# A change to a kernel

A Trainium2 kernel in Tile for eight cores. Each change is traced through the code before it is run; then its result is given, and at the end why.

## The inputs

From the reference program:

~~~python
D_MODEL = 1024
BATCH = 1
SEQ = 512
DEPTH = 2
GRID_W = 64
CTX_LEN = 256
HEAD_DIM = 64
N_HEADS_A = 8
N_KV_A = 2
N_HEADS_B = 8
N_HEADS_C = 8
N_KV_C = 2
MIX_WIDTH = HEAD_DIM * (N_HEADS_A + N_HEADS_B + N_HEADS_C)
Q_BLOCK = 128
NB_ROWS = 8
NB_COLS = 16
WINDOW = 128
ROPE_THETA = 10000.0
EPS = 1e-6
IN_SIZES = (
    N_HEADS_A * HEAD_DIM, N_KV_A * HEAD_DIM, N_KV_A * HEAD_DIM,
    N_HEADS_B * HEAD_DIM, N_HEADS_B * HEAD_DIM, N_HEADS_B * HEAD_DIM,
    N_HEADS_C * HEAD_DIM, N_KV_C * HEAD_DIM, N_KV_C * HEAD_DIM,
    MIX_WIDTH,
)
IN_WIDTH = sum(IN_SIZES)
kernel_name = "hybrid_parallel_groups_flow_backbone"
_drawn_inputs = setup_float32
def setup_float32(seed: int = 0) -> dict:
    key = jax.random.key(0)
    ks = jax.random.split(key, 14)
    f32 = jnp.float32
    n_rel = (2 * NB_ROWS - 1, 2 * NB_COLS - 1)
    return {
        "x": jax.random.normal(ks[0], (BATCH, SEQ, D_MODEL), f32),
        "c": jax.random.normal(ks[1], (BATCH, D_MODEL), f32),
        "ctx": jax.random.normal(ks[2], (BATCH, CTX_LEN, D_MODEL), f32),
        "c_ctx": jax.random.normal(ks[3], (D_MODEL,), f32),
        "norm_w": 1.0 + 0.05 * jax.random.normal(ks[4], (DEPTH, D_MODEL), f32),
        "ada_w": jax.random.normal(ks[5], (DEPTH, D_MODEL, 3 * D_MODEL), f32) * D_MODEL ** -0.5,
        "ada_b": 0.02 * jax.random.normal(ks[6], (DEPTH, 3 * D_MODEL), f32),
        "w_in": jax.random.normal(ks[7], (DEPTH, D_MODEL, IN_WIDTH), f32) * D_MODEL ** -0.5,
        "w_out": jax.random.normal(ks[8], (DEPTH, MIX_WIDTH, D_MODEL), f32) * MIX_WIDTH ** -0.5,
        "q_norm_a": 1.0 + 0.05 * jax.random.normal(ks[9], (DEPTH, HEAD_DIM), f32),
        "k_norm_a": 1.0 + 0.05 * jax.random.normal(ks[10], (DEPTH, HEAD_DIM), f32),
        "rpb_b": 0.1 * jax.random.normal(ks[11], (DEPTH, N_HEADS_B) + n_rel, f32),
        "sink_c": 0.5 * jax.random.normal(ks[12], (DEPTH, N_HEADS_C), f32),
        "final_norm_w": 1.0 + 0.05 * jax.random.normal(ks[13], (D_MODEL,), f32),
    }
def setup_float32(seed=0):
    import zlib
    import numpy as np
    out = dict(_drawn_inputs(seed))
    spreads = {}
    factors = {'norm_w': 2.723,
     'ada_b': 2.702,
     'q_norm_a': 8.0,
     'k_norm_a': 8.0,
     'rpb_b': 8.0,
     'sink_c': 64.0}
    for name, (base, spread) in spreads.items():
        noise = np.random.default_rng([zlib.crc32(name.encode()), seed]).standard_normal(out[name].shape)
        drawn = base * np.exp(spread * noise) if base else spread * noise
        out[name] = __import__('jax').numpy.asarray(drawn.astype(out[name].dtype))
    for name, factor in factors.items():
        out[name] = (out[name] * factor).astype(out[name].dtype)
    return out
def setup_inputs():
    return {k: jnp.asarray(v).astype(jnp.bfloat16) for k, v in setup_float32(0).items()}
~~~

## The kernel

This version passes the check below. Parts that the changes do not touch are left out, as marked.

~~~python
import numpy as np
from concourse import mybir
import concourse.bass as bass
A = mybir.AluOpType
F = mybir.ActivationFunctionType
X = mybir.AxisListType.X
bf = mybir.dt.bfloat16
f16 = mybir.dt.float16
f32 = mybir.dt.float32
CORES = ("core_a", "core_b", "hbm")
G8 = [list(range(8))]
NEG = -1.0e30
def input_shard_spec():
    return {
# ... lines 15 to 17 left out
        "ada_b": (None, CORES),
# ... lines 19 to 21 left out
def _consts():
# ... lines 23 to 27 left out
    win = np.full((64, 64), NEG, np.float32)
# ... lines 29 to 32 left out
    mt = np.tile(win.T, (2, 1))
# ... lines 34 to 39 left out
    S = np.concatenate([-sin, sin], 1).reshape(4, 128, 64).transpose(1, 0, 2)
# ... lines 41 to 45 left out
class Buf:
    def __init__(self, tag, bufs, make):
        self.tag, self.bufs, self.make, self.t = tag, bufs, make, None
    def __call__(self):
        if self.t is None:
            self.t = self.make()
        return self.t
def _buf(key):
    k = key[0] if isinstance(key, tuple) else key
    return k if isinstance(k, Buf) else None
class Plan:
    LAT = 200.0
# ... lines 58 to 67 stand in the diff
        deps = [set() for _ in range(n)]
        wr, rd = {}, {}
        for i, (eng, dur, fn, r, w, at) in enumerate(self.tasks):
            for k in r:
                deps[i] |= set(wr.get(k, ())[-1:])
                rd.setdefault(k, []).append(i)
            for k in w:
                deps[i] |= set(wr.get(k, ())[-1:]) | set(rd.get(k, ()))
                wr.setdefault(k, []).append(i)
                rd[k] = []
            deps[i].discard(i)
        succ = [[] for _ in range(n)]
        for i in range(n):
            for d in deps[i]:
                succ[d].append(i)
        def lat(a, b):
            ea, eb = self.tasks[a][0], self.tasks[b][0]
            return self.SAME[ea] if ea == eb else (0.0 if "X" in (ea, eb) else self.LAT)
        prio = [0.0] * n
        for i in reversed(range(n)):
            prio[i] = self.tasks[i][1] + max((lat(i, j) + prio[j] for j in succ[i]), default=0.0)
        users = {}
        bufs = [set() for _ in range(n)]
        for i, t in enumerate(self.tasks):
            for k in t[3] + t[4]:
                b = _buf(k)
                if b is not None:
                    bufs[i].add(b)
                    users.setdefault(b, []).append(i)
        for b in users:
            users[b] = sorted(set(users[b]))
# ... lines 99 to 107 stand in the diff
                    if len(q) >= b.bufs:
                        old = q[-b.bufs]
                        if any(u not in done for u in users[old]):
                            return None
                        t = max([t] + [done[u] + (self.LAT if self.tasks[u][0] != self.tasks[i][0] else 0.0) for u in users[old]])
            return t
        alloc = set()
# ... lines 115 to 121 stand in the diff
                    continue
                eng = self.tasks[i][0]
                st = e if eng == "X" else max(e, free.get(eng, 0.0))
                seen.append((st, i))
                key = (st, -prio[i], i)
                if best is None or key < best[0]:
                    best = (key, i, st)
            assert best is not None, "no task can start"
            _, i, st = best
            eng, dur = self.tasks[i][0:2]
            if eng != "X":
                st0, lim = st, st + min(0.6 * dur, 250.0)
                for st2, j in seen:
                    if self.tasks[j][0] == eng and st2 < lim and prio[j] - (st2 - st0) > prio[i] - (st - st0):
                        i, st = j, st2
            left.discard(i)
            start[i], done[i] = st, st + self.tasks[i][1]
            free[self.tasks[i][0]] = done[i]
            for b in bufs[i]:
# ... lines 141 to 157 stand in the diff
    nc = tc.nc
    eye, small_np, cs_np = _consts()
    d_eye = nc.inline_tensor(eye, name="c_eye")
    d_small = nc.inline_tensor(small_np.astype(mybir.dt.np(bf)), name="c_small")
    d_cs = nc.inline_tensor(cs_np, name="c_cs")
    pools = []
    def pool(**kw):
        p = tc.sbuf_pool(**kw)
        pools.append(p)
        return p.__enter__()
    cst = pool(name="cst", bufs=1)
    wrk = pool(name="wrk", bufs=2)
    pp = tc.psum_pool(name="ps", bufs=1)
    ps = pp.__enter__()
    def bank(tag, name, dt=f32, shape=None):
        return ps.tile(shape or [128, 512], dt, name=name, tag=tag, bufs=2)
    def one(name="one", dt=f32, shape=None):
        return bank("one", name, dt, shape)
    V, S, P, T, D = nc.vector, nc.scalar, nc.gpsimd, nc.tensor, nc.sync
    def after(inst, dep):
        tc.add_manual_dep(inst.ins, dep.ins.name, mybir.DependencyInfo(mybir.DependencyClass.Sync, mybir.DependencyReason.DATA), reason="order")
    dum = cst.tile([1, 2], f32, name="dum")
# ... lines 180 to 200 stand in the diff
    pid = D.partition_id()
    W = [cst.tile([128, 8, 768], bf, name=f"W{l}", tag=f"w{l}") for l in range(2)]
    kv = pid // 4
    def load_w(l, part):
        src = ins["w_in"][l].rearrange("(c p) n -> p c n", p=128)
        r64, g64 = pid * 64, kv * 64
        offs = [r64, r64 + 2304, r64 + 768, g64 + 512, g64 + 2816, r64 + 1280,
# ... lines 208 to 214 stand in the diff
    smallc = cst.tile([128, 512], bf, name="smallc")
    anti, mq, mtr = smallc[:, 0:128], smallc[:, 128:192], smallc[:, 192:256]
    tri = smallc[:, 256:512].rearrange("p (a b) -> p a b", a=2)
# ... lines 218 to 223 stand in the diff
    def loads_after_hx(dep):
        ds = [D.dma_start(out=smallc[:], in_=d_small[:])]
        ds += load_bias(0)
        ds += load_w(0, range(6, 12))
        ds.append(D.dma_start(out=snk[:], in_=ins["sink_c"][:, :].rearrange("l o -> o l").broadcast_to([128, 2])))
# ... lines 229 to 235 stand in the diff
            after(d, dep)
    HB = [[cst.tile([128, 14, 64], bf, name=f"HB{l}{q}", tag=("hb1" if q else f"hb0{l}")) for q in range(2)] for l in range(1)]
    BT = [cst.tile([128, 14, 64], bf, name=f"BT{l}") for l in range(2)]
    def load_bias(l):
        ds = []
        if l == 1:
            HB.append([cst.tile([128, 14, 64], bf, name=f"HB{l}{q}", tag=("hb1" if q else f"hb0{l}")) for q in range(2)])
        for q in range(2):
            for h in range(2):
                d0 = (1 - h) if q == 0 else h
                v = d_stg[l]
                src = bass.AP(v.tensor, v.offset + 31 * d0, [(1, 64), (31, 14), (1, 64)])
                ds.append(D.dma_start(out=HB[l][q][64 * h:64 * h + 64, :, :], in_=src))
        return ds
    def mask_q(l):
        P.tensor_tensor(HB[l][0][:], HB[l][0][:], mq.unsqueeze(1).broadcast_to([128, 14, 64]), A.add)
    def mask_t(l):
        P.tensor_tensor(BT[l][:], HB[l][1][:, ::-1, ::-1], mtr.unsqueeze(1).broadcast_to([128, 14, 64]), A.add)
    WO = [cst.tile([128, 3, 4, 1024], bf, name=f"WO{l}", tag=f"wo{l}") for l in range(2)]
    def load_wo(l):
        w = ins["w_out"][l]
        return [D.dma_start(out=WO[l][:, i], in_=w[512 * i:512 * i + 512, :].rearrange("(p d) n -> p d n", p=128)) for i in (1, 0, 2)]
    mhalf = cst.tile([128, 4], f32, name="mhalf")
    P.memset(mhalf[:], -0.5)
    onesb = cst.tile([128, 128], bf, name="onesb")
    P.memset(onesb[:], 1.0)
    epsc = cst.tile([128, 1], f32, name="epsc")
    P.memset(epsc[:], 1e-6)
# ... lines 264 to 270 stand in the diff
    idb = cst.tile([128, 128], bf, name="idb")
    idh = cst.tile([128, 128], f16, name="idh")
    nbT = cst.tile([128, 22], f32, name="nbT")
    modall = [cst.tile([128, 8, 3, 2], f32, name=f"modall{l}") for l in range(2)]
    sx = [cst.tile([128, 8, 2], f32, name=f"sx{l}") for l in range(2)]
    def mod_mm(l, pm):
        for j in range(3):
            for c in range(8):
                T.matmul(pm[:, 4 * j:4 * j + 4], lhsT=ada[l][:, c, 128 * j:128 * j + 128], rhs=ch[:, c, :], start=(c == 0), stop=(c == 7))
    def mod_sum(l, pm, m1, m2):
        pmv = pm[:, 0:12].rearrange("p (j e v) -> p j e v", j=3, e=2)
        V.tensor_tensor(m1[:], pmv[:, :, 0, :], nbT[:, 16 + 3 * l:19 + 3 * l].unsqueeze(2).broadcast_to([128, 3, 2]), A.add)
        return V.tensor_tensor(m2[:], pmv[:, :, 1, :], m1[:], A.add)
    def mod_scale(l):
        ma = modall[l][:].rearrange("p r j v -> p (r j) v")
        return V.scalar_tensor_tensor(sx[l][:], ma[:, 8:16, :], 1.0, nbT[:, 8 * l:8 * l + 8].unsqueeze(2).broadcast_to([128, 8, 2]), A.add, A.mult)
# ... lines 287 to 289 left out
    def rope_a(l):
        for q in range(2):
            P.tensor_tensor(CW[:, :, q, 0, :], cs[:, 0], wq32[:, l, q, :].unsqueeze(1).broadcast_to([128, 4, 64]), A.mult)
            for hf in range(2):
                a, b = 32 * hf, 32 - 32 * hf
                P.tensor_tensor(SW[:, :, q, 0, a:a + 32], cs[:, 1, :, a:a + 32], wq32[:, l, q, b:b + 32].unsqueeze(1).broadcast_to([128, 4, 32]), A.mult)
    XT = cst.tile([128, 8, 96], f32, name="XT")
    hTx = cst.tile([128, 8, 64], f16, name="hTx")
    hTc = cst.tile([128, 8, 32], f16, name="hTc")
# ... lines 299 to 307 left out
    RU = [cst.tile([128, 4, 96], f16, name=f"RU{h}") for h in range(3)]
# ... lines 309 to 319 left out
    def bc(ap, shape):
        return ap.broadcast_to(shape)
    def psum(tag, dt=f32, shape=None):
        return Buf(tag, 2, lambda: bank(tag, tag, dt, shape))
    def sbuf(tag, bufs, shape, dt):
        return Buf(tag, bufs, lambda: wrk.tile(shape, dt, name=tag, tag=tag, bufs=bufs))
    cx, xx = slice(64, 96), slice(0, 64)
    def h4(hf):
        return slice(4 * hf, 4 * hf + 4)
    def table(add, func, r, w):
        add("ACT", 1400, lambda: S.activation(dum[:, 0:1], dum[:, 1:2], func), r, w)
    def inv_rms(add, v, r):
        sl = (xx, cx)[v]
        n = sl.stop - sl.start
        pr = psum("one")
# ... lines 335 to 350 stand in the diff
        add("DVE", 85, lambda: V.scalar_tensor_tensor(cf[:], sg[:], 1.0, cc2[:], A.add, A.mult), ["sg", "cc2"], ["cf"])
        add("DVE", 77, lambda: V.tensor_scalar(cf2[:], cf[:], 0.5, 0.0, A.mult, A.add), ["cf"], ["cf2"])
        add("DVE", 77, lambda: V.tensor_copy(ch[:, :, 0:2].rearrange("p c v -> p v c"), cf2[:]), ["cf2"], ["ch0"])
        add("DVE", 85, lambda: V.tensor_tensor(ch[:, :, 2:4].rearrange("p c v -> p v c"), cf2[:], ch[:, :, 0:2].rearrange("p c v -> p v c"), A.subtract), ["ch0"], ["ch"])
        add("DVE", 135, lambda: V.tensor_copy(idb[:], idf[:]), ["idf"], ["idb"])
        pt = psum("one", bf, [128, 1024])
        add("PE", 20, lambda: T.transpose(pt()[:, 0:22], nb[0:22, :], idb[0:22, 0:22]), ["nb", "idb"], [pt])
        add("DVE", 88, lambda: V.tensor_copy(nbT[:], pt()[:, 0:22]), [pt], ["nbT"])
        pm = psum("one")
        m1, m2 = wrk.tile([128, 3, 2], f32, name="m1", bufs=1), cst.tile([128, 3, 2], f32, name="m2_0")
        add("PE", 620, lambda: mod_mm(0, pm()), ["ada", "ch"], [pm])
# ... lines 362 to 365 left out
        add("POOL", 60, send_mod, ["m2"], ["tm"])
        add("X", 3400, None, ["tm"], ["modall"])
        add("DVE", 85, lambda: mod_scale(0), ["modall"], ["sx"])
        px = [psum("st", bf, [128, 4, 96]) for _ in range(2)]
        for hf in range(2):
            def tr(hf=hf):
                for c in range(4):
                    T.transpose(px[hf]()[:, c, :], xl[:, 512 * hf + 128 * c:512 * hf + 128 * c + 128], idb[0:96, 0:96])
            add("PE", 330, tr, ["xl", "idb"], [px[hf]])
            add("ACT", 412, lambda hf=hf: S.activation(sqt[:, h4(hf), :], px[hf]()[:], F.Square, scale=1.0 / 32), [px[hf]], [("sq", hf)])
            add("DVE", 465, lambda hf=hf: V.tensor_copy(XT[:, h4(hf), :], px[hf]()[:]), [px[hf]], [("X", hf), (px[hf], "e")])
        for v in (1, 0):
            inv_rms(add, v, [("sq", 0), ("sq", 1)])
        ma = modall[0][:].rearrange("p r j v -> p (r j) v")
        tmp = sbuf("scr", 3, [128, 8, 96], f32)
        tmp2 = sbuf("scr", 3, [128, 8, 96], f32)
        xs = [("X", 0), ("X", 1)]
        add("DVE", 332, lambda: V.tensor_tensor(tmp()[:, :, cx], XT[:, :, cx], bc(rsb[:, cx].unsqueeze(1), [128, 8, 32]), A.mult), xs + [("rs", 1)], [(tmp, 1)])
        add("DVE", 602, lambda: V.tensor_tensor(tmp()[:, :, xx], XT[:, :, xx], bc(rsb[:, xx].unsqueeze(1), [128, 8, 64]), A.mult), xs + [("rs", 0)], [(tmp, 0)])
        add("DVE", 332, lambda: V.tensor_tensor(tmp2()[:, :, cx], tmp()[:, :, cx], bc(sx[0][:, :, 1:2], [128, 8, 32]), A.mult), [(tmp, 1), "sx"], [(tmp2, 1)])
        add("DVE", 335, lambda: V.tensor_tensor(hTc[:], tmp2()[:, :, cx], bc(ma[:, 0:8, 1:2], [128, 8, 32]), A.add), [(tmp2, 1)], ["hTc"])
        for c in range(8):
            if c < 4:
                add("ACT", 333, lambda c=c: S.activation(hTx[:, c, :], tmp()[:, c, xx], F.Identity, bias=ma[:, c, 0:1], scale=sx[0][:, c, 0:1]), [(tmp, 0), "sx"], [("hTx", c)])
            else:
                add("DVE", 223, lambda c=c: V.tensor_scalar(hTx[:, c, :], tmp()[:, c, xx], sx[0][:, c, 0:1], ma[:, c, 0:1], A.mult, A.add), [(tmp, 0), "sx"], [("hTx", c)])
        def send(i, dst, src):
            cc.remote_dma_broadcast_einops(dst[:], src[:], remote_sem=cc.sems[i], repeat="R p c t -> S p c R t")
            cc.wait_inc(cc.sems[i], 16, acquire=[dst[:]])
        hx = [("hTx", c) for c in range(8)]
        add("POOL", 60, lambda: send(1, HC, hTc), ["hTc"], ["HC"])
        add("POOL", 60, lambda: send(2, HX, hTx), hx + ["HC"], ["HX"])
        add("X", 4500, None, ["HC"], ["end"])
        add("X", 1500, None, ["HX"], ["end2"])
        table(add, F.Exp, [("sd", 0), ("sd", 1)] + hx[0:4], ["exp"])
        g = ["HX", "cs", "wqk"]
        add("POOL", 336, lambda: P.tensor_copy(wq32[:], wqk[:]), g, ["wq32"])
        add("POOL", 336, lambda: P.tensor_copy(CW[:, :, 0, 1, :], cs[:, 0]), g, ["CWc"])
        add("POOL", 336, lambda: P.tensor_copy(CW[:, :, 1, 1, :], CW[:, :, 0, 1, :]), g + ["CWc"], ["CWd"])
# ... lines 405 to 411 stand in the diff
        add = pl.add
        full = l == 0
        w = 96 if full else 64
        hx, vgw, late = (3200, 8500, 12000) if full else (3200, 0, 0)
        qk, sbs = {}, {}
        def project(t, p, a, cb=None):
            first = None
            for c in range(8):
                m = T.matmul(p()[:, 0:384], lhsT=ht(t, c), rhs=W[l][:, c, a:a + 384], start=(c == 0), stop=(c == 7))
                first = first or m
            if cb:
                cb(first)
# ... lines 424 to 439 left out
        def qk_post(j, nq):
# ... lines 441 to 447 left out
            add("ACT", 180 + 64 * nq, lambda: S.activation(sq()[:, :, q0:2, :], sb()[:, :, q0:2, 0, :], F.Square, scale=0.125), both, [sq])
            def red():
                V.tensor_reduce(ss()[:, :, q0:2], sq()[:, :, q0:2, :], axis=X, op=A.add)
                V.tensor_scalar(ss()[:, :, q0:2], ss()[:, :, q0:2], 1e-6, 0.0, A.add, A.add)
            add("DVE", 270 + 133 * nq, red, [sq], [ss])
            add("POOL", 300 + 330 * nq, lambda: P.tensor_tensor(rs()[:, :, q0:2], ss()[:, :, q0:2], mhalf[:, 0:2 * nq].rearrange("p (t q) -> p t q", t=2), A.pow), [ss], [rs])
            if t0 < 4:
                m2 = sbuf("rm2", 2, [128, 2, 2, 2, 64], f32)
                def swap():
                    for hf in range(2):
                        a, b = 32 * hf, 32 - 32 * hf
                        P.tensor_tensor(m2()[:].rearrange("p t q h d -> p (t q h) d")[:, :, a:a + 32],
                                        sb()[:].rearrange("p t q h d -> p (t q h) d")[:, :, b:b + 32],
                                        SW[:, t0:t0 + 2].rearrange("p t q h d -> p (t q h) d")[:, :, a:a + 32], A.mult)
                add("POOL", 1362, swap, both + ["SW"], [m2])
                add("DVE", 602, lambda: V.tensor_tensor(m1()[:].rearrange("p t q h d -> p (t q h d)"), sb()[:].rearrange("p t q h d -> p (t q h d)"),
                                                        CW[:, t0:t0 + 2].rearrange("p t q h d -> p (t q h d)"), A.mult), both + ["CW"], [m1])
                add("DVE", 335, lambda: V.tensor_tensor(m1()[:, :, :, 0, :], m1()[:, :, :, 0, :], m2()[:, :, :, 0, :], A.add), [m2], [m1])
                add("POOL", 680, lambda: P.tensor_tensor(q()[:, :, 1, :, :], m1()[:, :, :, 1, :], m2()[:, :, :, 1, :], A.add), [m1, m2], [(q, "C", 0), (q, "C", 1)])
            else:
                add("POOL", 350 * nq, lambda: P.tensor_tensor(m1()[:, :, q0:2, 0, :], sb()[:, :, q0:2, 0, :], bc(wq32[:, l, q0:2, :].unsqueeze(1), [128, 2, nq, 64]), A.mult), both, [m1])
            add("DVE", 70 + 133 * nq, lambda: V.tensor_tensor(q()[:, :, 0, q0:2, :], m1()[:, :, q0:2, 0, :], bc(rs()[:, :, q0:2].unsqueeze(3), [128, 2, nq, 64]), A.mult), [m1, rs], [(q, "A")])
        def qk_tr(j, nq, hs):
            t0, q = 2 * j, qk[j]
            n = len(hs)
            ptq = psum("one", f16, [128, n, 256])
            tk = slice(256 * j, 256 * j + 256)
            keys = [(q, "B", 0), (q, "B", 1)] if hs == (2,) else [(q, "A"), (q, "C", 0), (q, "C", 1)]
            def tr():
                for k, h in enumerate(hs):
# ... lines 478 to 488 left out
                    add("DVE", 198, lambda: V.tensor_scalar(QT[0:64, h0:h1, tk], ptq()[0:64, :, :], 0.125, 0.0, A.mult, A.add), [ptq], kq + [(ptq, "e")])
# ... lines 490 to 502 left out
            add("DVE", 270, lambda: V.scalar_tensor_tensor(gt[:, pos(t)[0], pos(t)[1], :], th()[:], 1.0, p()[:, 192:384], A.add, A.mult), [p, th], [("gt", t), (p, "e")])
# ... lines 504 to 507 left out
        def s_ctx(h, t):
            s = psum("s", f32, [128, 2, 256])
            def mm():
                for i in range(2):
                    T.matmul(s()[:, i, :], lhsT=QT[:, h, 128 * (t + i):128 * (t + i) + 128], rhs=KT[:, h, 512:768], start=True, stop=True)
            add("PE", 240, mm, [("QR", h), ("QT", h, t // 2), ("KT", h, 2)], [s])
            add("DVE", 598, lambda: V.tensor_reduce(mc[l][h][:, t:t + 2], s()[:], axis=X, op=A.max, negate=True), [s], [("mc", h, t)])
        def s_pass(h, t):
# ... lines 516 to 518 left out
            def mm():
                q = QT[:, h, 128 * t:128 * t + 128]
                T.matmul(s()[:, 0:n], lhsT=q, rhs=KT[:, h, 128 * lo:128 * hi], start=True, stop=(h == 0))
                if h == 1:
                    if t > 0:
                        T.matmul(s()[:, 0:128], lhsT=idb[:], rhs=tri[:, 0, :], start=False, stop=(t == 3))
                    if t < 3:
                        T.matmul(s()[:, n - 128:n], lhsT=idb[:], rhs=tri[:, 1, :], start=False, stop=True)
                if h == 2:
                    o = (6 - 2 * t) * 64
                    T.matmul(s()[:, 0:512], lhsT=anti, rhs=HB[l][0][:].rearrange("p d c -> p (d c)")[:, o:o + 512], start=False, stop=True)
            add("PE", (240, 260, 460)[h], mm, [("QR", h), ("QT", h, t // 2)] + all_k(h) + (["biasq"] if h == 2 else []), [s])
            add("DVE", 65 + 1.04 * n, lambda: V.tensor_reduce(mt[l][h][:, t:t + 1], s()[:, 0:n], axis=X, op=A.max, negate=True), [s], [("mt", h, t)])
        def rows(h, t0, n, key):
            pr = psum("one")
            def mm():
                for i in range(n):
                    T.matmul(pr()[0:65, 128 * i:128 * i + 128], lhsT=Mz[h][:, t0 + i, :], rhs=idh[:], start=True, stop=True)
# ... lines 537 to 541 left out
                add("DVE", 130, lambda: V.scalar_tensor_tensor(Mz[1][:, 0:4, 64], mt[l][1][:, 0:4], nsnk[:, l:l + 1], mc[l][1][:], A.min, A.min), r + ["snk"], [("Mz", h, 0)])
            else:
                add("DVE", 130, lambda: V.tensor_tensor(Mz[h][:, 0:4, 64], mt[l][h][:, 0:4], mc[l][h][:], A.min), r, [("Mz", h, 0)])
            rows(h, 0, 4, ("QR", h))
        def st_pass(h, k, PT):
# ... lines 547 to 550 left out
            def mm():
                T.matmul(s()[:, 0:n], lhsT=KT[:, h, 128 * k:128 * k + 128], rhs=QT[:, h, 128 * lo:128 * hi], start=True, stop=not masked)
                if masked and h == 2:
                    o = (6 - 2 * k) * 64
                    T.matmul(s()[:, 0:512], lhsT=idb[:], rhs=BTf[l][:, o:o + 512], start=False, stop=True)
                elif masked:
                    if k > 0:
                        T.matmul(s()[:, 0:128], lhsT=idb[:], rhs=tri[:, 0, :], start=False, stop=(k == 3))
                    if k < 3:
                        T.matmul(s()[:, n - 128:n], lhsT=idb[:], rhs=tri[:, 1, :], start=False, stop=True)
# ... lines 561 to 563 left out
        nb = nt // 2
        def normalise(h, y):
            rec = sbuf("rec", 3, [128, 2, 3], f32)
            yg = sbuf("yg", 2, [128, 2, 3, 64], f32)
            if h == 1:
# ... lines 569 to 571 left out
                if full:
                    add("ACT", 190, lambda: S.activation(es()[:, :, 2], Mz[1][:, 4:6, 64], F.Exp, bias=sinkf[:, l:l + 1]), [("Mz", 1, 4), "snk"], [(es, 1)])
                add("DVE", 75, lambda: V.scalar_tensor_tensor(dn()[:, :, 0:nb], es()[:, :, 0:nb], 2.0, y()[:, :, :, 64], A.mult, A.add), [y, (es, 0), (es, 1)], [dn])
                add("DVE", 100, lambda: V.reciprocal(rec()[:, :, 0:nb], dn()[:, :, 0:nb]), [dn], [rec])
            else:
                add("DVE", 100, lambda: V.reciprocal(rec()[:, :, 0:nb], y()[:, :, :, 64]), [y], [rec])
            add("DVE", 65 + 67 * nt, lambda: V.tensor_tensor(yg()[:, :, 0:nb, :], y()[:, :, :, 0:64], gt[:, :, 0:nb, 64 * h:64 * h + 64], A.mult), [y] + [("gt", t) for t in range(nt)], [yg])
            for a in range(2):
                add("DVE", 65 + 67 * nb, lambda a=a: V.tensor_tensor(U16[:, a, 0:nb, h, :], yg()[:, a, 0:nb, :], bc(rec()[:, a, 0:nb].unsqueeze(2), [128, nb, 64]), A.mult), [yg, rec], [("U", h, a)])
        def weigh(h, PT, y):
            def mm():
                for t in range(4):
                    ks = [k for k in range(6) if h != 1 or k > 3 or abs(k - t) <= 1]
                    for i, k in enumerate(ks):
                        T.matmul(y()[:, pos(t)[0], pos(t)[1], :], lhsT=PT()[:, k, 128 * t:128 * t + 128], rhs=V1[l][:, k, h, :], start=(i == 0), stop=(i == len(ks) - 1))
            add("PE", 560 if h == 1 else 800, mm, [(PT, k) for k in range(6)] + [("V", t) for t in range(6)], [y])
        def ctx_scores(h, PC):
            s = psum("s", f32, [128, 2, 256])
            def mm1():
                for t in range(2):
                    T.matmul(s()[:, t, :], lhsT=QT[:, h, 512 + 128 * t:640 + 128 * t], rhs=KT[:, h, 512:768], start=True, stop=True)
            def mx():
                if h == 1:
                    V.tensor_reduce(mt[0][1][:, 4:6], s()[:], axis=X, op=A.max, negate=True)
                    V.tensor_scalar(Mz[1][:, 4:6, 64], mt[0][1][:, 4:6], nsnk[:, 0:1], 0.0, A.min, A.add)
                else:
                    V.tensor_reduce(Mz[h][:, 4:6, 64], s()[:], axis=X, op=A.max, negate=True)
            add("PE", 240, mm1, [("QRc", h), ("QT", h, 2), ("KT", h, 2)], [s])
            add("DVE", 860 if h == 1 else 598, mx, [s] + (["snk"] if h == 1 else []), [("Mz", h, 4)])
            rows(h, 4, 2, ("QRc", h))
            s2 = psum("st", f32, [128, 2, 256])
            def mm2():
                for i in range(2):
                    T.matmul(s2()[:, i, :], lhsT=KT[:, h, 512 + 128 * i:640 + 128 * i], rhs=QT[:, h, 512:768], start=True, stop=True)
            add("PE", 240, mm2, [("QRc", h), ("QT", h, 2), ("KT", h, 2)], [s2])
            add("ACT", 478, lambda: S.activation(PC()[:], s2()[:], F.Exp), [s2], [PC])
        def ctx_weigh(h, PC, y):
            def mm3():
                for t in range(2):
                    for i in range(2):
                        T.matmul(y()[:, t, 2, :], lhsT=PC()[:, i, 128 * t:128 * t + 128], rhs=V1[0][:, 4 + i, h, :], start=(i == 0), stop=(i == 1))
            add("PE", 140, mm3, [PC, ("V", 4), ("V", 5)], [y])
        def send_u(h):
            for k in range(2):
                pu = psum("s", f16, [64, 4, 96])
                def tr(k=k, pu=pu):
                    for t in ((0, 1, 4) if full else (0, 1)):
                        o = pu()[:, 2 * t:2 * t + 2, 0:64] if t < 4 else pu()[:, :, 64:96]
                        T.transpose(o, U16[:, k, min(t, 2), h, :], idh[:])
                add("PE", 200 if full else 140, tr, [("U", h, k)], [pu])
# ... lines 622 to 624 left out
                    add("DVE", 65 + 2.1 * w, lambda pu=pu: V.tensor_copy(SU[h][:, 4:8, 0:w], pu()[:, :, 0:w]), [pu], [("SU", h, 1)])
            def send():
                cc.remote_dma_broadcast_einops(RU[h][:, :, 0:w], SU[h][:, :, 0:w], remote_sem=cc.sems[h], rearrange="R (a b) S f -> S (R a) b f", sizes={"a": 16, "b": 4})
                cc.wait_inc(cc.sems[h], 16, acquire=[RU[h][:]])
            add("POOL", 60, send, [("SU", h, 0), ("SU", h, 1)], [("TU", h)])
            add("X", 1300, None, [("TU", h)], [("RU", h)])
        po = [psum("pp", f32, [128, 4, 96] if full else None) for _ in range(2)]
        def out_mm(h, hf, start, stop):
            i = (0, 2, 1)[h]
            def mm():
                if full:
                    for c in range(4):
                        n = 512 * hf + 128 * c
                        for d in range(4):
                            T.matmul(po[hf]()[:, c, :], lhsT=WO[0][:, i, d, n:n + 128], rhs=RU[h][:, d, :], start=(start and c == 0 and d == 0), stop=(stop and c == 3 and d == 3))
# ... lines 640 to 646 stand in the diff
        add("X", 0, None, [], [("ht", t) for t in range(4)], at=hx)
        add("X", 0, None, [], ["wvg"], at=vgw)
        for t in (4, 5, 0, 1, 2, 3):
            p = psum("pp")
            nq = 2 if full or t < 4 else 1
            add("PE", 1500 if t > 3 else 1300, lambda t=t, p=p, nq=nq: project(t, p, 0 if nq == 2 else 192, on_first if t == 4 else None), [("ht", t)], [p])
            qk_evac(t, p, nq)
            if nq == 1:
                v_post(t, p, 192)
        for j in (2, 0, 1):
            qk_tr(j, 2 if full or j < 2 else 1, (2,))
        if full:
            add("X", 0, None, [], ["hb0"], at=6500)
            add("POOL", 1650, lambda: mask_q(0), ["hb0"], ["biasq"])
            add("POOL", 1650, lambda: mask_t(0), ["hb0"], ["biast"])
        for j in (2, 0, 1):
            qk_post(j, 2 if full or j < 2 else 1)
            qk_tr(j, 2 if full or j < 2 else 1, (0, 1))
        for t in ((4, 5, 0, 1, 2, 3) if full else (0, 1, 2, 3)):
            vg(t)
        if full:
            def sinks():
                V.tensor_scalar(nsnk[:], snk[:], -1.0, 0.0, A.mult, A.add)
                V.tensor_copy(sinkf[:], snk[:])
            add("X", 0, None, [], ["snk0"], at=late)
            add("DVE", 130, sinks, ["snk0"], ["snk"])
        heads = (2, 0, 1)
        for h in heads:
# ... lines 675 to 682 left out
            y = psum("one", f32, [128, 2, nb, 65])
            PC = sbuf("PC", 1, [128, 2, 256], f16)
            if full:
# ... lines 686 to 691 left out
        if full:
            pm = psum("one")
            m1, m2 = wrk.tile([128, 3, 2], f32, name="m1", bufs=1), cst.tile([128, 3, 2], f32, name="m2_1")
            add("X", 0, None, [], ["ada1"], at=16000)
            add("PE", 750, lambda: mod_mm(1, pm()), ["ada1"], [pm])
            add("DVE", 300, lambda: mod_sum(1, pm(), m1, m2), [pm], ["m2"])
            def send_mod():
                cc.remote_dma_broadcast_einops(modall[1][:], m2[:], remote_sem=cc.sems[3], repeat="R p j v -> S p R j v")
                cc.wait_inc(cc.sems[3], 16, acquire=[modall[1][:]])
# ... lines 701 to 707 stand in the diff
            def gate_row():
# ... lines 709 to 719 stand in the diff
                P.tensor_copy(gb()[:, :, xx], bc(ma[:, 16:24, 0:1], [128, 8, 64]))
                P.tensor_copy(gb()[:, :, cx], bc(ma[:, 16:24, 1:2], [128, 8, 32]))
            add("POOL", 890, gate_cols, [], [gb], at=16000)
        else:
# ... lines 724 to 729 stand in the diff
                        T.matmul(po[hf]()[0:64, 128 * c:128 * c + 128], lhsT=res[k][:, 4 * hf + c, :], rhs=idb[:], start=(c == 0 and k == 0), stop=False)
            for hf in range(2):
                add("PE", 450, lambda hf=hf: residual(hf), ["r0", "r1"] + [("V", t) for t in range(4)] + [("gt", t) for t in range(4)], [po[hf]])
        add("X", 0, None, [], ["wo"], at=20000 if full else 16000)
        for h in heads[0:2]:
            for hf in range(2):
                out_mm(h, hf, h == heads[0], False)
        for hf in range(2):
            out_mm(heads[2], hf, False, True)
        if full:
            table(add, F.Sqrt, last + [("SU", 1, 0)], ["sqrt"])
            ma = modall[1][:].rearrange("p r j v -> p (r j) v")
            tmp = sbuf("scr", 3, [128, 8, 96], f32)
            tmp2 = sbuf("scr", 3, [128, 8, 96], f32)
            for v, sl in ((1, cx), (0, xx)):
                wd = sl.stop - sl.start
                for hf in range(2):
                    add("DVE", 65 + 4.2 * wd, lambda hf=hf, sl=sl: V.tensor_tensor(tmp2()[:, h4(hf), sl], po[hf]()[:, :, sl], gb()[:, h4(hf), sl], A.mult), [po[hf], gb], [(tmp2, v, hf)])
                parts = [slice(0, 8)] if v else [h4(0), h4(1)]
                for k, c in enumerate(parts):
                    n = c.stop - c.start
                    src = [(tmp2, v, 0), (tmp2, v, 1)] if v else [(tmp2, v, k)]
                    add("DVE", 65 + 1.04 * n * wd, lambda c=c, sl=sl: V.tensor_tensor(XT[:, c, sl], tmp2()[:, c, sl], XT[:, c, sl], A.add), src, [("X", v, k)])
                    add("ACT", 95 + 0.83 * n * wd, lambda c=c, sl=sl: S.activation(sqt[:, c, sl], XT[:, c, sl], F.Square, scale=1.0 / 32), [("X", v, k)], [("sq", v, k)])
                inv_rms(add, v, [("sq", v, k) for k in range(len(parts))])
            add("DVE", 332, lambda: V.tensor_tensor(tmp()[:, :, cx], XT[:, :, cx], bc(sx[1][:, :, 1:2], [128, 8, 32]), A.mult), [("X", 1, 0), "sx1"], [(tmp, 1)])
            add("DVE", 332, lambda: V.tensor_tensor(tmp()[:, :, cx], tmp()[:, :, cx], bc(rsb[:, cx].unsqueeze(1), [128, 8, 32]), A.mult), [("rs", 1)], [(tmp, 1)])
            add("DVE", 335, lambda: V.tensor_tensor(hTc[:], tmp()[:, :, cx], bc(ma[:, 0:8, 1:2], [128, 8, 32]), A.add), [(tmp, 1)], ["hTc"])
# ... lines 758 to 770 stand in the diff
            ns = [slice(512 * hf, 512 * hf + 512) for hf in range(2)]
            fz = [sbuf("scr", 3, [64, 512], f32) for _ in range(2)]
            for hf in range(2):
                add("ACT", 615, lambda hf=hf: S.activation(sqt[0:64].rearrange("p c t -> p (c t)")[:, 0:512], po[hf]()[0:64, :], F.Square, scale=1.0 / 32, accum_out=ssx[:, hf:hf + 1]), [po[hf]], [("ss", hf), (po[hf], "s")])
                add("DVE", 602, lambda hf=hf: V.tensor_tensor(fz[hf]()[:], po[hf]()[0:64, :], fw[:, ns[hf]], A.mult), [po[hf], (po[hf], "s")], [fz[hf]])
            add("DVE", 130, lambda: V.tensor_scalar(ssx[:, 2:3], ssx[:, 0:1], ssx[:, 1:2], 1e-6, A.add, A.add), [("ss", 0), ("ss", 1)], ["ms"])
            add("POOL", 505, lambda: P.tensor_tensor(ssx[:, 3:4], ssx[:, 2:3], mhalf[0:64, 0:1], A.pow), ["ms"], ["rs"])
            add("ACT", 520, lambda: S.activation(fin[:, 0:512], fz[0]()[:], F.Copy, scale=ssx[:, 3:4]), [fz[0], "rs"], ["f0"])
            add("DVE", 396, lambda: V.tensor_scalar(fin[:, 512:1024], fz[1]()[:], ssx[:, 3:4], 0.0, A.mult, A.add), [fz[1], "rs"], ["f1"])
        return pl
    def exchange_h():
        with tc.collective(replica_groups=G8, shared_outs=[HX[:], HC[:]], sems=2) as cc:
            r1, r2 = cc.sems
            cc.remote_dma_broadcast_einops(HC[:], hTc[:], remote_sem=r1, repeat="R p c t -> S p c R t")
            cc.remote_dma_broadcast_einops(HX[:], hTx[:], remote_sem=r2, repeat="R p c t -> S p c R t")
            cc.wait_inc(r1, 16, acquire=[HC[:]])
            cc.wait_inc(r2, 16, acquire=[HX[:]])
    P.memset(KT[64:65, :, :], 1.0)
    for l in range(2):
        P.memset(V1[l][:, :, :, 64:65], 2.0)
    d_gate = nc.dram_tensor("d_gate", [1024], f32)
    gbc = cst.tile([128, 1024], f32, name="gbc")
    WOg = WO[1][:].bitcast(f16)
# ... lines 794 to 799 stand in the diff
        with tc.collective(replica_groups=G8, shared_outs=[modall[0][:], HC[:], HX[:]], sems=3) as cc:
            start_plan(cc).run()
        for l in range(2):
            with tc.collective(replica_groups=G8, shared_outs=[RU[h][:] for h in range(3)] + ([modall[1][:]] if l == 0 else []), sems=4 - l) as cc:
                layer_plan(l, cc, loads_layer1 if l else loads_after_hx).run()
            if l == 0:
# ... lines 806 to 808 left out
        for hf in range(2):
            cc.remote_dma_broadcast_einops(allf[hf][:], fin[:, 512 * hf:512 * hf + 512], remote_sem=cc.sems[hf], repeat="R p f -> S p R f")
        for hf in range(2):
            cc.wait_inc(cc.sems[hf], 16, acquire=[allf[hf][:]])
    for hf in range(2):
        n = slice(512 * hf, 512 * hf + 512)
        D.dma_start(out=outs[0][0].rearrange("(r t) n -> t r n", r=8)[:, :, n], in_=allf[hf][:])
    pp.__exit__(None, None, None)
    for p in reversed(pools):
        p.__exit__(None, None, None)
~~~

## The check

Each version is built for the chip and then run in the instruction-level simulator with its race detector on. The run must end, and the outputs must be finite and agree with the reference within bounds. A version can fail by a data race, a semaphore race, a deadlock, NaN or inf, wrong values, a read of memory that it has not written, or a refusal by the build. The simulator fills memory that was never written with NaN and refuses most reads of bytes that still belong to an earlier tile. Tile gives a tile its slot at its first write; tiles of one tag take their slots in the order in which the code first writes them, while other ready work may be reordered; a deadlock over slots is found when the kernel is built. The race detector takes semaphore waits and drains, with what follows from them, as order. Queue order serves between TensorE's matmuls and transposes, except in the row-tile case below; on another engine it does not order a compute instruction's write after an earlier compute instruction's read, whatever the distance. It also counts as data races, when nothing orders them, two engines on one PSUM bank and 32-partition quadrant, reads included; two matmuls from different row tiles of one tiling mode into one bank and quadrant; and two Pool instructions in which different Q7 cores both read or both write the same 16 partitions, the cores being counted from each operand's start partition. A wait on an engine's compute instruction covers its earlier compute instructions. Most reads of SBUF or PSUM bytes last written under another tensor's name are refused, padding included.

## Change 1, to the kernel above

~~~diff
--- before.py
+++ after.py
@@ -58,10 +58,11 @@
     SAME = {"PE": 0.0, "DVE": 130.0, "ACT": 190.0, "POOL": 100.0, "X": 0.0}
     def __init__(self):
         self.tasks = []
-        self.fills = set()
+        self.fills = {}
     def add(self, eng, dur, fn, r=(), w=(), at=0.0, fill=False):
         if fill:
-            self.fills.add(len(self.tasks))
+            self.fills[len(self.tasks)] = dur if eng == "ANY" else {eng: dur}
+            dur = 0.0
         self.tasks.append((eng, float(dur), fn, tuple(r), tuple(w), float(at)))
     def run(self):
         n = len(self.tasks)
@@ -99,9 +100,9 @@
         done, start = {}, {}
         free = {}
         order = {}
-        left = set(range(n)) - self.fills
+        left = set(range(n)) - set(self.fills)
         def earliest(i):
-            t = max([self.tasks[i][5]] + [done[d] + lat(d, i) for d in deps[i]])
+            t = max([self.tasks[i][5]] + [done[d] + lat(d, i) for d in deps[i] if d in done])
             for b in bufs[i]:
                 if b not in alloc:
                     q = order.get(b.tag, [])
@@ -115,7 +116,7 @@
         while left:
             best, seen = None, []
             for i in left:
-                if any(d not in done for d in deps[i]):
+                if any(d not in done and d not in self.fills for d in deps[i]):
                     continue
                 e = earliest(i)
                 if e is None:
@@ -141,17 +142,26 @@
                 if b not in alloc:
                     alloc.add(b)
                     order.setdefault(b.tag, []).append(b)
+        used = {}
         for i in sorted(self.fills):
-            eng, dur = self.tasks[i][0:2]
-            t = max([self.tasks[i][5]] + [done[d] + lat(d, i) for d in deps[i]])
-            for a, b in sorted((start[j], done[j]) for j in start if self.tasks[j][0] == eng):
-                if b > t:
-                    if a >= t + dur + 100.0:
-                        break
-                    t = b
-            start[i], done[i] = t, t + dur
+            best = None
+            for eng, dur in self.fills[i].items():
+                need = dur + 100.0 if eng == "POOL" else 0.55 * dur
+                t = max([self.tasks[i][5]] + [done[d] + self.LAT for d in deps[i]])
+                for a, b in sorted((start[j], done[j]) for j in start if used.get(j, self.tasks[j][0]) == eng):
+                    if b > t:
+                        if a >= t + need:
+                            break
+                        t = b
+                if best is None or t + dur < best[0]:
+                    best = (t + dur, t, eng)
+            done[i], start[i], used[i] = best
+            t = start[i]
+            assert all(start[j] > t for j in succ[i]), "a filler comes too late"
         for i in sorted(range(n), key=lambda i: (start[i], i)):
-            if self.tasks[i][2] is not None:
+            if self.tasks[i][0] == "ANY":
+                self.tasks[i][2](used[i])
+            elif self.tasks[i][2] is not None:
                 self.tasks[i][2]()
         return max(done.values())
 def kernel(tc, ins, outs):
@@ -180,21 +190,21 @@
     V.memset(dum[:], 1.0)
     cc2 = cst.tile([128, 2, 8], bf, name="cc2")
     S.dma_start(out=cc2[:, 0, :], in_=ins["c"][0].rearrange("(p c) -> p c", p=128))
-    S.dma_start(out=cc2[:, 1, :], in_=ins["c_ctx"][:].rearrange("(p c) -> p c", p=128))
+    D.dma_start(out=cc2[:, 1, :], in_=ins["c_ctx"][:].rearrange("(p c) -> p c", p=128))
     ada = [cst.tile([128, 8, 384], bf, name="ada0", tag="ada")]
     D.dma_start(out=ada[0][:], in_=ins["ada_w"][0].rearrange("(p c) n -> p c n", p=128))
     idf = cst.tile([128, 128], f32, name="idf")
     S.dma_start(out=idf[:], in_=d_eye[:])
+    S.activation(dum[:, 0:1], dum[:, 1:2], F.Tanh)
     nb = cst.tile([28, 128], bf, name="nb")
-    S.dma_start(out=nb[0:16, :], in_=ins["norm_w"][:, :].rearrange("l (c p) -> (l c) p", p=128))
-    S.dma_start(out=nb[16:22, :], in_=ins["ada_b"][:, :].rearrange("l (j p) -> (l j) p", p=128))
-    S.activation(dum[:, 0:1], dum[:, 1:2], F.Tanh)
+    D.dma_start(out=nb[0:16, :], in_=ins["norm_w"][:, :].rearrange("l (c p) -> (l c) p", p=128))
+    D.dma_start(out=nb[16:22, :], in_=ins["ada_b"][:, :].rearrange("l (j p) -> (l j) p", p=128))
     xl = cst.tile([96, 1024], bf, name="xl", tag="xl")
     D.dma_start(out=xl[0:64, :], in_=ins["x"][0])
     D.dma_start(out=xl[64:96, :], in_=ins["ctx"][0])
     wqk = cst.tile([128, 2, 2, 64], bf, name="wqk")
-    D.dma_start(out=wqk[:, :, 0, :], in_=ins["q_norm_a"][:, :].rearrange("(o l) d -> o l d", o=1).broadcast_to([128, 2, 64]))
-    D.dma_start(out=wqk[:, :, 1, :], in_=ins["k_norm_a"][:, :].rearrange("(o l) d -> o l d", o=1).broadcast_to([128, 2, 64]))
+    for i, k in enumerate(("q_norm_a", "k_norm_a")):
+        P.dma_start(out=wqk[:, :, i, :], in_=ins[k][:, :].rearrange("(o l) d -> o l d", o=1).broadcast_to([128, 2, 64]))
     cs = cst.tile([128, 2, 4, 64], f32, name="cs")
     stg = cst.tile([1, 2, 592], bf, name="stg")
     V.memset(stg[:], 0.0)
@@ -208,7 +218,6 @@
                 g64 + 640, g64 + 2944, r64 + 1792, r64 + 3072, r64 + 4096, r64 + 3584]
         return [D.dma_start(out=W[l][:, :, 64 * i:64 * i + 64], in_=src[:, :, bass.ds(offs[i], 64)]) for i in part]
     load_w(0, range(2))
-    D.dma_start(out=cs[:].rearrange("p a b c -> p (a b c)"), in_=d_cs[:])
     for l in range(2):
         D.dma_start(out=stg[0:1, l, 48:513], in_=ins["rpb_b"][l, 0].rearrange("(o d) j -> o (d j)", o=1))
     d_stg = nc.dram_tensor("d_stg", [2, 592], bf)
@@ -218,6 +227,7 @@
     snk = cst.tile([128, 2], bf, name="snk")
     def loads_after_mod(dep):
         ds = load_w(0, range(2, 6))
+        ds.append(D.dma_start(out=cs[:].rearrange("p a b c -> p (a b c)"), in_=d_cs[:]))
         ds.append(D.dma_start(out=d_stg[:, :].rearrange("(o l) j -> o l j", o=1), in_=stg[:]))
         for d in ds:
             after(d, dep)
@@ -229,7 +239,6 @@
         ada.append(cst.tile([128, 8, 384], bf, name="ada1", tag="ada"))
         ds.append(D.dma_start(out=ada[1][:], in_=ins["ada_w"][1].rearrange("(p c) n -> p c n", p=128)))
         ds += load_wo(0)
-        ds += load_wo(1)
         ds += load_bias(1)
         ds += load_w(1, range(12))
         for d in ds:
@@ -264,7 +273,6 @@
     KT = cst.tile([128, 3, 768], f16, name="KT")
     QT = cst.tile([128, 3, 768], f16, name="QT")
     V.memset(KT[64:128], 0.0)
-    V.memset(QT[64:128], 0.0)
     Mz = [cst.tile([128, 6, 65], f16, name=f"Mz{h}") for h in range(3)]
     V1 = [cst.tile([128, 6, 3, 65], f16, name=f"V1{l}") for l in range(2)]
     ch = cst.tile([128, 8, 4], f16, name="ch")
@@ -335,16 +343,22 @@
         def mm():
             for c in range(8):
                 T.matmul(pr()[:, 0:n], lhsT=onesb[:], rhs=sqt[:, c, sl], start=(c == 0), stop=(c == 7))
-        add("PE", 300, mm, r, [pr])
+        add("PE", 300, mm, r, [pr, ("pr", v)])
         add("ACT", 145 + 0.83 * n, lambda: S.activation(sd[:, sl], pr()[:, 0:n], F.Sqrt, bias=epsc[:]), [pr, "sqrt"], [("sd", v)])
         add("DVE", 65 + 6.3 * n, lambda: V.reciprocal(rsb[:, sl], sd[:, sl]), [("sd", v)], [("rs", v)])
+    def warm(add, n, r):
+        pw = psum("pp")
+        def mm():
+            for _ in range(n):
+                T.matmul(pw()[:], lhsT=onesb[:], rhs=ada[-1][:, 0:2, 0:256], start=True, stop=True)
+        add("PE", 430 * n, mm, r, [pw])
     def start_plan(cc):
         pl = Plan()
         add = pl.add
         sg = cst.tile([128, 2, 8], f32, name="sg")
         cf = cst.tile([128, 2, 8], f32, name="cf")
         cf2 = cst.tile([128, 2, 8], f32, name="cf2")
-        for k, t in (("cc2", 2600), ("idf", 3000), ("ada", 4500), ("nb", 3500), ("xl", 5300), ("wqk", 5600), ("cs", 9700)):
+        for k, t in (("cc2", 2300), ("idf", 5000), ("ada", 4900), ("nb", 5000), ("xl", 5400), ("wqk", 6600), ("cs", 11000)):
             add("X", 0, None, [], [k], at=t)
         add("ACT", 110, lambda: S.activation(sg[:], cc2[:], F.Tanh, scale=0.5), ["cc2"], ["sg"])
         table(add, F.Sqrt, ["sg"], ["sqrt"])
@@ -405,7 +419,9 @@
         add("POOL", 680, lambda: [P.tensor_copy(SW[:, :, q, 1, :], cs[:, 1]) for q in range(2)], g, ["SWc"])
         add("POOL", 3000, lambda: rope_a(0), ["wq32"] + g, ["CWa"])
         add("POOL", 1000, lambda: [P.memset(m[:], 0.0) for m in Mz], g, ["Mz"])
-        add("DVE", 135, lambda: V.tensor_copy(idh[:], idf[:]), ["idf", "hTc"], ["idh"])
+        add("DVE", 135, lambda: V.tensor_copy(idh[:], idf[:]), ["idf"] + hx, ["idh"])
+        add("DVE", 1207, lambda: V.memset(QT[64:128], 0.0), hx, ["qz"])
+        warm(add, 10, [("pr", 0)])
         return pl
     def layer_plan(l, cc, on_first):
         pl = Plan()
@@ -640,7 +656,7 @@
                 else:
                     for d in range(4):
                         T.matmul(po[hf]()[0:64, :], lhsT=RU[h][:, d, 0:64], rhs=WOg[:, i, d, 512 * hf:512 * hf + 512], start=False, stop=(stop and d == 3))
-            add("PE", 700 if full else 880, mm, [("RU", h), "wo"], [po[hf]])
+            add("PE", 700 if full else 880, mm, [("RU", h), "wo"] + ([] if full else [("wg", i, hf, d) for d in range(4)]), [po[hf]])
         if not full:
             add("POOL", 1400, lambda: P.memset(QT[64:65, :, 0:512], 0.0), [], [("QR", h) for h in range(3)])
         add("X", 0, None, [], [("ht", 4), ("ht", 5)])
@@ -701,7 +717,7 @@
             add("POOL", 60, send_mod, ["m2"], ["tm"])
             add("X", 1700, None, ["tm"], ["modall1"])
             add("DVE", 85, lambda: mod_scale(1), ["modall1"], ["sx1"])
-            add("X", 0, None, [], ["hb1"], at=45000)
+            add("X", 0, None, [], ["hb1"], at=28000)
             add("POOL", 1650, lambda: mask_q(1), ["hb1"], ["biasq1"], fill=True)
             add("POOL", 1650, lambda: mask_t(1), ["hb1"], ["biast1"], fill=True)
             add("POOL", 3000, lambda: rope_a(1), [], ["CW", "SW"], at=20000)
@@ -709,11 +725,6 @@
                 D.dma_start(out=d_gate[:].rearrange("(c p) -> p c", p=128), in_=modall[1][:].rearrange("p r j v -> p (r j) v")[:, 16:24, 0])
                 D.dma_start(out=gbc[:], in_=d_gate[:].rearrange("(o n) -> o n", o=1).broadcast_to([128, 1024]))
             add("X", 5000, gate_row, ["modall1"], ["gbc"])
-            for j, i in enumerate((1, 0, 2)):
-                for hf in range(2):
-                    for d in range(4):
-                        n = slice(512 * hf, 512 * hf + 512)
-                        add("POOL", 1150, lambda i=i, d=d, n=n: P.tensor_tensor(WOg[:, i, d, n], WO[1][:, i, d, n], gbc[:, n], A.mult), ["gbc"], [], at=31000 + 6000 * j, fill=True)
             gb = sbuf("scr", 3, [128, 8, 96], f32)
             def gate_cols():
                 ma = modall[0][:].rearrange("p r j v -> p (r j) v")
@@ -724,6 +735,11 @@
             res = [cst.tile([128, 8, 64], bf, name=f"res{i}") for i in range(2)]
             add("POOL", 520, lambda: P.tensor_copy(res[0][:], XT[:, :, xx]), [], ["r0"], at=17000)
             add("POOL", 1000, lambda: P.tensor_tensor(res[1][:], XT[:, :, xx], res[0][:], A.subtract), ["r0"], ["r1"])
+            for j, i in enumerate((1, 0, 2)):
+                for hf in range(2):
+                    for d in range(4):
+                        n = slice(512 * hf, 512 * hf + 512)
+                        add("ANY", {"POOL": 1150.0, "DVE": 600.0}, lambda e, i=i, d=d, n=n: (P if e == "POOL" else V).tensor_tensor(WOg[:, i, d, n], WO[1][:, i, d, n], gbc[:, n], A.mult), [], [("wg", i, hf, d)], at=9000 + 4000 * j, fill=True)
             def residual(hf):
                 for c in range(4):
                     for k in range(2):
@@ -758,13 +774,16 @@
             add("X", 6500, None, ["hTc"], ["end"])
             for hf in range(2):
                 add("DVE", 331, lambda hf=hf: V.tensor_tensor(tmp()[:, h4(hf), xx], XT[:, h4(hf), xx], bc(rsb[:, xx].unsqueeze(1), [128, 4, 64]), A.mult), [("rs", 0), ("X", 0, hf)], [(tmp, 0, hf)])
-            for c in (0, 4, 1, 5, 2, 6, 3, 7):
+            for c in (0, 4, 3, 7, 1, 5, 2, 6):
                 r = [(tmp, 0, c // 4), "sx1"]
-                if c < 4:
+                if c in (3, 7):
+                    add("POOL", 300, lambda c=c: P.tensor_scalar(hTx[:, c, :], tmp()[:, c, xx], sx[1][:, c, 0:1], ma[:, c, 0:1], A.mult, A.add), r, [("hTx", c)])
+                elif c < 4:
                     add("ACT", 333, lambda c=c: S.activation(hTx[:, c, :], tmp()[:, c, xx], F.Identity, bias=ma[:, c, 0:1], scale=sx[1][:, c, 0:1]), r, [("hTx", c)])
                 else:
                     add("DVE", 223, lambda c=c: V.tensor_scalar(hTx[:, c, :], tmp()[:, c, xx], sx[1][:, c, 0:1], ma[:, c, 0:1], A.mult, A.add), r, [("hTx", c)])
             hx_ = [("hTx", c) for c in range(8)]
+            warm(add, 7, [("pr", 0), "hTc"])
             add("X", 3000, None, hx_, ["end2"])
             table(add, F.Exp, [("sd", 0), ("sd", 1)] + hx_, ["exp"])
         else:
@@ -794,6 +813,8 @@
     fin = cst.tile([64, 1024], bf, name="fin")
     fw = cst.tile([64, 1024], bf, name="fw", tag="xl")
     def loads_layer1(first):
+        for d in load_wo(1):
+            after(d, first)
         after(D.dma_start(out=fw[:], in_=ins["final_norm_w"][:].rearrange("(o n) -> o n", o=1).broadcast_to([64, 1024])), first)
     E = mybir.EngineType
     with tc.manual_schedule(engines={E.PE, E.Activation, E.DVE, E.Pool}):
~~~

### Trace

1. The hunks, in order.
 - `Plan`: `fills` becomes a dict that holds, for each filler task, a dict of engine to duration. Tasks may depend on unplaced fillers. The placement loop chooses an engine and asserts `start[j] > t`.
 - Loads: `c_ctx` and `nb` move to the sync queue, and `wqk` moves to `P.dma_start`. `cs` moves into `loads_after_mod`.
 - `load_wo(1)` moves from `loads_after_hx` to `loads_layer1`.
 - `V.memset(QT[64:128], 0.0)` becomes a task of `start_plan`, and `idh` is written later.
 - `inv_rms` adds the key `("pr", v)`. `warm` writes a `pp` bank from `onesb` and `ada[-1]`.
 - The 24 `WOg` products go from layer 0 on Pool to layer 1 on `"ANY"`, and `out_mm` gains `wg` keys.
 - `hb1` is set to 28000. `hTx` chunks 3 and 7 go to Pool.

2. Planner keys. `lat` evaluates `self.SAME[ea] if ea == eb`, and `SAME` has no `"ANY"`. Can two fillers of that kind be joined? Each has `r=[]` and its own key `("wg", i, hf, d)`, so no such pair exists, and filler to PE takes `LAT`. Layer 0's mask fillers are added as `POOL`, whose entry is a dict with one engine. Their dependency `hb1` is an X task, which is in `done`. Neither writes a key that layer 0 reads.

3. Filler coverage, layer 1. The loop `for j, i in enumerate((1, 0, 2))` makes 3 × 2 × 4 = 24 fillers, released at 9000, 13000 and 17000. `out_mm` sets `i = (0, 2, 1)[h]` and reads `("wg", i, hf, d)` for four d.
 - First trip: h=2, i=1, hf=0.
 - Middle: h=0, i=0.
 - Last: h=1, i=2, hf=1.
 Fillers are added in the `else:` branch, ahead of the `out_mm` calls, so the writer precedes the reader in the list. Columns written are `512*hf` to `512*hf+512`, exactly the columns that matmul reads.

4. Does a matmul read a slice before its product is emitted? Readiness lets `out_mm` start without the filler in `done`, so the plan could put it first. The line `assert all(start[j] > t for j in succ[i])` stops that at build time. Emission sorts by start, so every passing plan writes before the read, and Tile then adds the wait. Whether the assertion holds depends on the gaps. The first reader waits for `wo` at 16000, leaving 7000 ns for eight products at 600 on DVE or 1150 on Pool. The last eight have from 17000 until RU[1] has travelled 1300 after its send. Durations come partly from omitted lines, so the assertion cannot be fully computed; the room looks adequate.

5. Who writes WO[1] before the products? `loads_layer1(first)` is called by `cb(first)` when project t=4 is emitted. Its `("ht", 4)` X task has `at=0.0`, so that project is planned near the start and the load is emitted before 9000. If the DMA is late, the product waits on its semaphore; the plan's numbers are not data order. `gbc` is written by `gate_row` in layer 0, earlier in program order, and Tile tracks it although the `gbc` key was dropped. `WOg` is the same tile viewed as f16, 2 bytes over 2 bytes, element onto itself.

6. Engine legality of the product on V: bf16 and fp32 inputs, both SBUF from partition 0, f16 output in SBUF. The Trainium skill's Vector page warns about two SBUF inputs starting in different quadrants; both start in quadrant 0.

7. `warm` operands. `ada[-1][:, 0:2, 0:256]` is 512 bf16 columns, and the output `pw()[:]` is 512 fp32, one 2 KiB bank, the limit the PSUM page gives. Which tile is `ada[-1]`? The closure runs at emission. In the start plan the list holds only ada0. In layer 0 the append in `loads_after_hx` has run at the first project, so it is ada1, loaded there. ada1 shares tag `ada`; its DMA then waits for the start plan's warm matmuls to release ada0, and those need nothing from that DMA.

8. Slots of `pp`. In layer 0 two `po` buffers are live until the epilogue. Could `pw` take a slot too early and lock? Its read key `("pr", 0)` follows the squares, which follow `XT`, which follow the reads of both `po` columns for v=0. `hTc` closes the v=1 side: it follows `(tmp, 1)`, whose chain includes both v=1 reads. So both `po` tiles are finished before `pw` is written. Nothing reads `pw`; each matmul has `start=True` and only PE touches that bank.

9. `QT[64:128]` memset on DVE after `hx`. Its readers are the score matmuls of the two layers, and the row-64 evacuations are writes of the layers, all emitted after `start_plan(cc).run()`. The order memset, then rows, is kept. `idh` is likewise first used in layer 0; the start plan's transposes use `idb`.

10. `cs` now arrives through `loads_after_mod`. The line calling it is left out. The start plan's readers carry `g`, which holds `HX`, reached only through `hTx`, `sx`, `modall` and `m2`. A callback tied to the modulation matmuls is emitted before those. `wqk` by Pool DMA copies bf16 to bf16, with a broadcast source, which a DMA may have.

11. Pool `tensor_scalar` for c=3 and 7: `tmp()`, `sx[1]`, `ma` and `hTx` are all SBUF from partition 0, so no PSUM operand. Does the new writer race with the first exchange still reading `hTx`? Tile orders a write after an earlier DMA read by its completion, whichever engine writes. The second exchange reads after all eight chunks through tracked dependencies. Each core keeps its own 16 partitions in both instructions.

12. Queue stall. `load_bias(1)` takes the `hb1` slot after `mask_t(0)`, and the sync queue may wait there before `load_w(1)`. `mask_t(0)` needs only HB0 and the constants in `smallc`, loaded earlier on that queue, so the wait ends. `load_wo(1)` waits only on a layer 1 matmul.

13. Forecast: no certain fault appears. The riskiest new access is `out_mm` reading `WOg` slices now produced in the same layer; the start assertion together with Tile's tracking closes it. The remaining doubts are that assertion's uncomputed margin, and the omitted lines.

Verdict before the run: it passes the check (chance of passing: 81 in 100).

### Result

The version passed the check.

## Why change 1 passed

A near version deadlocked:

~~~text
concourse.bass_interp.DeadlockException: Deadlock detected!
Tile ada1_366 (needed by I-367, InstDMACopy from kernel.py::240) is waiting for a slot of tag 'ada' of pool 'cst' (bufs=1); all of that tag's slots are held by ada0_108.
If the tiles on a line above must be live at the same time, raise bufs= for their tag or give some of them another tag.
Core 0, ins I-841, InstMatmult from kernel.py::287 deadlocked waiting for instruction I-367, InstDMACopy from kernel.py::240 to complete in instruction I-841
Core 0, ins I-842, InstMatmult from kernel.py::287 deadlocked waiting for instruction I-367, InstDMACopy from kernel.py::240 to complete in instruction I-842
[cut]
~~~

From that version to this one:

~~~diff
--- before.py
+++ after.py
@@ -347,9 +347,9 @@
         add("ACT", 145 + 0.83 * n, lambda: S.activation(sd[:, sl], pr()[:, 0:n], F.Sqrt, bias=epsc[:]), [pr, "sqrt"], [("sd", v)])
         add("DVE", 65 + 6.3 * n, lambda: V.reciprocal(rsb[:, sl], sd[:, sl]), [("sd", v)], [("rs", v)])
-    def warm(add, n, r, src):
+    def warm(add, n, r):
         pw = psum("pp")
         def mm():
             for _ in range(n):
-                T.matmul(pw()[:], lhsT=onesb[:], rhs=src, start=True, stop=True)
+                T.matmul(pw()[:], lhsT=onesb[:], rhs=ada[-1][:, 0:2, 0:256], start=True, stop=True)
         add("PE", 430 * n, mm, r, [pw])
     def start_plan(cc):
@@ -422,5 +422,5 @@
         add("DVE", 135, lambda: V.tensor_copy(idh[:], idf[:]), ["idf"] + hx, ["idh"])
         add("DVE", 1207, lambda: V.memset(QT[64:128], 0.0), hx, ["qz"])
-        warm(add, 10, [("pr", 0)], ada[0][:, 0:2, 0:256])
+        warm(add, 10, [("pr", 0)])
         return pl
     def layer_plan(l, cc, on_first):
@@ -784,5 +784,5 @@
                     add("DVE", 223, lambda c=c: V.tensor_scalar(hTx[:, c, :], tmp()[:, c, xx], sx[1][:, c, 0:1], ma[:, c, 0:1], A.mult, A.add), r, [("hTx", c)])
             hx_ = [("hTx", c) for c in range(8)]
-            warm(add, 7, [("pr", 0), "hTc"], ada[0][:, 0:2, 0:256])
+            warm(add, 7, [("pr", 0), "hTc"])
             add("X", 3000, None, hx_, ["end2"])
             table(add, F.Exp, [("sd", 0), ("sd", 1)] + hx_, ["exp"])
~~~

The place most easily broken is the operand of the layer 0 filler matmuls. Pool `cst` has `bufs=1`, and `ada0` and `ada1` share tag `ada`. `loads_after_hx` appends `ada1` and starts the DMA into it when the first layer 0 projection is emitted; that first write takes the only slot, so `ada0` must have no later use behind the matmuls on the tensor queue that read `ada1`.

The line that keeps this right is `rhs=ada[-1][:, 0:2, 0:256]`, read inside `mm`, when the task is emitted. In the start plan the list holds only `ada0`, whose last reads then come before the `ada1` load. In layer 0 the last element is `ada1`, already the slot's owner.

The near version passed `ada[0][:, 0:2, 0:256]` to both calls. Its second call, near the end of layer 0, kept `ada0` live, so the load of `ada1` could not get the slot. The message says so: `ada1_366`, needed by I-367, waits while `ada0_108` holds tag `ada`. The listed matmuls I-841 and I-842 wait for I-367; I-367 is the `ada1` load and the matmuls come from `mod_mm`, so they are the layer 1 modulation, which reads `ada[l]`. The layer 0 filler matmuls reading `ada0` stand behind them on the tensor queue, so the cycle closes.

The message gives the single slot of tag `ada` and its holder; Tile frees that slot only after the old tile's last use.

The trace in hindsight. Step 7 decided it: it asked which tile `ada[-1]` is at each emission and noted the shared tag. It said the load waits for "the start plan's warm matmuls" and that those need nothing from that DMA; the code agrees.

Recounted: 3 × 2 × 4 = 24 fillers, released at 9000, 13000 and 17000; 16000 − 9000 = 7000; 2 × 256 = 512 columns, one 2 KiB fp32 bank.

Step 4 left the filler assertion open; the pass settles it, since a violation would have stopped the build. Steps 4 and 10 rested on left-out lines: the durations, and the caller of `loads_after_mod`. The result bears both out for the simulator; the chip was not run.

To carry over. When a change adds a late reader of a tile whose tag has one slot, check which tile the name selects at emission and whether a successor with that tag was loaded before it.
